# A change to a kernel

A Trainium2 kernel in raw Bass for eight cores. Each change is traced through the code before it is run; then its result is given, and at the end why.

## The inputs

From the reference program:

~~~python
D_MODEL = 1024
BATCH = 1
SEQ = 512
DEPTH = 2
N_MIXERS = 2
N_LAYERS_A = (DEPTH + N_MIXERS - 1) // N_MIXERS
N_LAYERS_B = DEPTH // N_MIXERS
D_FF = 2816
FFN_RESIDUAL_SCALE = 0.5
N_SUBLAYER_NORMS = 6
SGU_DIM = 2 * D_MODEL
SGU_GROUPS = 8
SGU_GROUP_DIM = SGU_DIM // SGU_GROUPS
CHUNK = 128
CONV_DIM = D_MODEL
CONV_WIDTH = 31
EPS = 1e-6
kernel_name = "hybrid_sgu_conformer_conv_macaron"
_drawn_inputs = setup_inputs
def setup_inputs(seed: int = 0) -> dict:
    key = jax.random.key(seed)
    ks = jax.random.split(key, 18)
    f32 = jnp.float32
    nrm = lambda k, shape, scale: (jax.random.normal(k, shape, f32) * scale).astype(f32)
    x = jax.random.normal(ks[0], (BATCH, SEQ, D_MODEL), f32)
    norm_g = 1.0 + nrm(ks[1], (DEPTH, N_SUBLAYER_NORMS, D_MODEL), 0.05)
    ff_w_gate = nrm(ks[2], (DEPTH, 2, D_MODEL, D_FF), D_MODEL ** -0.5)
    ff_w_up = nrm(ks[3], (DEPTH, 2, D_MODEL, D_FF), D_MODEL ** -0.5)
    ff_w_down = nrm(ks[4], (DEPTH, 2, D_FF, D_MODEL), D_FF ** -0.5)
    sgu_w_in = nrm(ks[5], (N_LAYERS_A, D_MODEL, 2 * SGU_DIM), D_MODEL ** -0.5)
    sgu_ln_g = 1.0 + nrm(ks[6], (N_LAYERS_A, SGU_DIM), 0.05)
    sgu_ln_b = nrm(ks[7], (N_LAYERS_A, SGU_DIM), 0.02)
    sgu_w_spatial = nrm(ks[8], (N_LAYERS_A, SGU_GROUPS, CHUNK, CHUNK), CHUNK ** -0.5)
    sgu_b_spatial = 1.0 + nrm(ks[9], (N_LAYERS_A, SGU_GROUPS, CHUNK), 0.1)
    sgu_w_out = nrm(ks[10], (N_LAYERS_A, SGU_DIM, D_MODEL), SGU_DIM ** -0.5)
    conv_w_pw1 = nrm(ks[11], (N_LAYERS_B, D_MODEL, 2 * CONV_DIM), D_MODEL ** -0.5)
    conv_w_dw = nrm(ks[12], (N_LAYERS_B, CONV_WIDTH, CONV_DIM), CONV_WIDTH ** -0.5)
    conv_b_dw = nrm(ks[13], (N_LAYERS_B, CONV_DIM), 0.02)
    conv_ln_g = 1.0 + nrm(ks[14], (N_LAYERS_B, CONV_DIM), 0.05)
    conv_ln_b = nrm(ks[15], (N_LAYERS_B, CONV_DIM), 0.02)
    conv_w_pw2 = nrm(ks[16], (N_LAYERS_B, CONV_DIM, D_MODEL), CONV_DIM ** -0.5)
    return {
        "x": x, "norm_g": norm_g,
        "ff_w_gate": ff_w_gate, "ff_w_up": ff_w_up, "ff_w_down": ff_w_down,
        "sgu_w_in": sgu_w_in, "sgu_ln_g": sgu_ln_g, "sgu_ln_b": sgu_ln_b,
        "sgu_w_spatial": sgu_w_spatial, "sgu_b_spatial": sgu_b_spatial, "sgu_w_out": sgu_w_out,
        "conv_w_pw1": conv_w_pw1, "conv_w_dw": conv_w_dw, "conv_b_dw": conv_b_dw,
        "conv_ln_g": conv_ln_g, "conv_ln_b": conv_ln_b, "conv_w_pw2": conv_w_pw2,
    }
def setup_inputs(seed=0):
    import zlib
    import numpy as np
    out = dict(_drawn_inputs(seed))
    spreads = {}
    factors = {'sgu_ln_b': 6.467, 'conv_ln_b': 5.229}
    for name, (base, spread) in spreads.items():
        noise = np.random.default_rng([zlib.crc32(name.encode()), seed]).standard_normal(out[name].shape)
        drawn = base * np.exp(spread * noise) if base else spread * noise
        out[name] = __import__('jax').numpy.asarray(drawn.astype(out[name].dtype))
    for name, factor in factors.items():
        out[name] = (out[name] * factor).astype(out[name].dtype)
    return out
~~~

## The kernel

This version passes the check below. Parts that the changes do not touch are left out, as marked.

~~~python
from contextlib import ExitStack
import numpy as np
import concourse.bass as bass
from concourse import mybir
F32 = mybir.dt.float32
F32R = mybir.dt.float32r
ACT = mybir.ActivationFunctionType
ALU = mybir.AluOpType
P = 128
CORES = 8
SEQ = 512
D_MODEL = 1024
KT = D_MODEL // P
# ... lines 14 to 17 left out
GROUPS = 8
GD = SGU_DIM // GROUPS
CHUNK = 128
# ... lines 21 to 23 left out
OWN = SEQ // CORES
BEFORE = 32
MID = BEFORE + OWN
SLOTS = 192
BAND = 32
STRIPS = P // BAND
M, L = (0, 1, 2), (1, 2)
X = (4, 5)
XS = slice(BAND * X[0], BAND * (X[-1] + 1))
WIDE = 512
SLABS = 4
PIECE = SLABS * WIDE
HALF = WIDE // 2
Y_WIDE = D_MODEL // STRIPS
# ... lines 38 to 40 left out
QUARTER = HALF // STRIPS
TAIL = TAIL_STEPS * QUARTER
KIND, SUPERS, OUT_BANDS, OUT_CHUNKS, PRE, POST = range(6)
SUBS = [("ffn", [(n, X) for n in FFN_SUPERS], X, (3, 4, 4), 0, 1),
        ("sgu", [((0, 1, 2, 3), X), ((4, 5, 6, 7), M)], M, (4, 4), 2, 3),
        ("ffn", [(n, M) for n in FFN_SUPERS], M, (3, 4, 4), 4, 5),
        ("ffn", [(n, M) for n in FFN_SUPERS], M, (3, 4, 4), 6, 7),
# ... lines 48 to 53 stand in the diff
PIECES = []
for q, sub in enumerate(SUBS):
    PIECES += [("in", q, s, half) for steps, _ in sub[SUPERS] for half in range(2) for s in steps]
    PIECES += [("out", q, j) for j in range(N_OUT[q])]
PLACE = {piece: n for n, piece in enumerate(PIECES)}
RING = 16
SPLIT = PIECES[:PLACE["in", 1, 4, 0]]
# ... lines 61 to 67 left out
        at = slot_of(piece)
# ... lines 69 to 77 left out
SLOT_USERS = slot_users()
# ... lines 79 to 103 left out
    if phase in WHOLE_BANKS and unit in WHOLE_BANKS[phase]:
# ... lines 105 to 115 left out
    steps, bands = SUBS[q][SUPERS][n]
# ... lines 117 to 119 left out
    for q, sub in enumerate(SUBS):
# ... lines 121 to 131 left out
DVE_TAPS, ACT_TAPS, OWN_TAPS = range(0, 11), range(11, 21), range(21, TAPS)
# ... lines 133 to 152 left out
    def at(self, event):
        return self.sem, self.count[event]
    def now(self, event):
        assert self.events[self.raised] == event, (self.events[self.raised], event)
        self.raised += 1
        return self.sem
def build_trunk(nc, x_in, params, spatial, causal, sgu_gain_shift, sgu_bias, weights, out):
    with ExitStack() as ctx:
# ... lines 161 to 165 left out
        def sb(name, shape, dt=F32, at=None):
            n = 4 * int(np.prod(shape[1:]))
            return nc.alloc_sbuf_tensor_at(name, shape, dt, offset=region(n) if at is None else at)
        x_fm = sb("x_fm", [P, KT, SLOTS])
        xs = sb("xs", [P, KT, SLOTS])
        sq = sb("sq", [P, KT, SLOTS])
        add_x = sb("add_x", [P, KT, BAND])
# ... lines 173 to 177 left out
        mid_at = region(4 * max(FT * (2 * P + 2 * BAND), (6 + 3 + 3) * WIDE + ST * MID,
# ... lines 179 to 181 left out
        h_x = sb("h_x", [P, FT, 2 * BAND], at=mid_at + 8 * FT * P)
        h_fm = sb("h_fm", [P, FT, MID], at=mid_at)
        v = sb("v", [P, STRIPS, WIDE], at=mid_at)
        v_x = sb("v_x", [P, len(X), WIDE], at=mid_at + 4 * STRIPS * WIDE)
        u = sb("u", [P, 3, WIDE], at=mid_at + 4 * 6 * WIDE)
        gated = sb("gated", [P, 3, WIDE], at=mid_at + 4 * 9 * WIDE)
        g_fm = sb("g_fm", [P, ST, MID], at=mid_at + 4 * 12 * WIDE)
        conv_in = sb("conv_in", [P, KT, MID], at=mid_at)
        conv_y = sb("conv_y", [P, KT, OWN], at=mid_at + 4 * KT * MID)
        conv_sq = sb("conv_sq", [P, KT, OWN], at=mid_at + 4 * KT * (MID + OWN))
        z_fm = sb("z_fm", [P, KT, OWN], at=mid_at + 4 * KT * (MID + 2 * OWN))
# ... lines 193 to 198 stand in the diff
        ln_inv = sb("ln_inv", [P, OWN], at=ln_at + 4 * OWN)
        gate = sb("gate", [P, 2, HALF])
        h_at = region(4 * 6 * HALF)
        h = sb("h", [P, 6, HALF], at=h_at)
        y = sb("y", [P, 3, Y_WIDE], at=h_at)
        y_w = sb("y_w", [P, D_MODEL], at=h_at + 4 * 2 * Y_WIDE)
        w_mix = sb("w_mix", [P, GROUPS, MID])
        mask = sb("mask", [P, MID])
        w_mix_x = sb("w_mix_x", [P, STRIPS, len(X), 2, BAND])
        w_spatial_x = sb("w_spatial_x", [P, len(X), 2, BAND])
        mask_x = sb("mask_x", [P, len(X), BAND])
# ... lines 210 to 218 left out
        same_token = sb("same_token", [P, BAND])
        par = sb("par", [P, N_PARAM])
        eps = sb("eps", [P, 1])
        four_eps = sb("four_eps", [P, 1])
# ... lines 223 to 226 left out
        y_ms = sb("y_ms", [P, 6])
# ... lines 228 to 246 left out
        bank = [ctx.enter_context(nc.psum_tensor(f"bank{i}", [P, WIDE], F32)) for i in range(8)]
# ... lines 248 to 251 left out
        def col(c):
            return slice(c, c + 1)
        def strip(g):
            return slice(BAND * g, BAND * (g + 1))
        def tokens(band, n=1):
            return slice(BAND * band, BAND * (band + n))
        def gain_row(row):
            return gains[:, row, :].rearrange("p (k o) -> p k o", o=1).broadcast_to([P, KT, BAND])
        def sums(phase, unit):
            return bank[bank_of(phase, unit)]
# ... lines 262 to 269 left out
        def turned_y(phase, band):
            return sums(phase, band)[:, Y_WIDE:2 * Y_WIDE]
# ... lines 272 to 279 left out
        def sem(name):
            return ctx.enter_context(nc.semaphore(name))
# ... lines 282 to 290 left out
        const_ready = Signal(sem("const_ready"), ["eps", "four_eps", "ones", "zero", "ident", "w_mix_x"])
        masked = Signal(sem("masked"), ["whole"] + [(g, n) for g in range(STRIPS) for n in range(len(X))])
        squared = Signal(sem("squared"), [(0, w) for w in (0, 1, "four", "two", "one")]
                         + [(q, unit, w) for q in range(1, len(SUBS)) for unit in (["w"] if q == 1 else []) + list(SUBS[q - 1][OUT_BANDS])
# ... lines 295 to 300 left out
        rooted = Signal(sem("rooted"), [e for q in range(len(SUBS)) for e in [("pre", q)]
                                        + ([("v",), ("vx",)] if is_kind(q, "sgu") else []) + ([("conv", b) for b in range(len(L))] if is_kind(q, "conv") else [])
                                        + ([("post", q, "w")] if q == 0 else []) + [("post", q, band) for band in SUBS[q][OUT_BANDS]]])
        y_w_scaled = Signal(sem("y_w_scaled"), range(2))
        y_scaled = Signal(sem("y_scaled"), out_bands)
        act_tap = Signal(sem("act_tap"), ACT_TAPS)
        conv_act = Signal(sem("conv_act"), [("squares", b) for b in range(len(L))] + [("z", b, k) for b in range(len(L)) for k in range(KT)])
        token_ready = Signal(sem("token_ready"), ["same"])
        lo_done = Signal(sem("lo_done"), hi_done.events)
        x_lo_done = Signal(sem("x_lo_done"), x_hi_done.events)
        xs_first = Signal(sem("xs_first"), range(KT))
        h_lo_done = Signal(sem("h_lo_done"), h_hi_done.events)
        w_step = Signal(sem("w_step"), [("stats", 0), ("stats", 1), "mv", "ms", "inv"] + [("x", k) for k in range(KT)] + ["xs"])
        rows_kept = Signal(sem("rows_kept"), ["rows"])
        made = Signal(sem("made"), [e for e in in_units if not is_kind(e[0][1], "sgu")])
        pre_scaled = Signal(sem("pre_scaled"), range(len(SUBS)))
# ... lines 317 to 323 stand in the diff
        shifted = Signal(sem("shifted"), [(band, n) for band in M for n in range(2)])
        u_step = Signal(sem("u_step"), [(band, w) for band in M for w in ("gain", "shift")])
        mix_step = Signal(sem("mix_step"), [(band, w) for band in M for w in ("mul", "add")])
        dve_tap = Signal(sem("dve_tap"), DVE_TAPS)
        own_tap = Signal(sem("own_tap"), [(j, w) for j in OWN_TAPS for w in ("mul", "add")])
        conv_dve = Signal(sem("conv_dve"), [(w, b) for words in (["sum"], ["mean", "centred"], ["var"], ["inv", "scaled"])
                                            for b in range(len(L)) for w in words])
        used = Signal(sem("used"), PIECES)
        parts_used = Signal(sem("parts_used"), SPLIT_SLABS)
        filled = Signal(sem("filled"), [(phase, band) for phase in BASE for band in bands_of(phase)[:-1] if phase[0] != "mix"])
# ... lines 334 to 336 left out
        y_moment = Signal(sem("y_moment"), out_bands)
        y_turned = Signal(sem("y_turned"), out_bands)
# ... lines 339 to 362 left out
        def complete(phase, band):
            if phase[0] == "mix":
                return mixed.at(band)
            if band not in bands_of(phase):
                return parts_used.at((("in", phase[1], band[1], 1) if phase[0] == "in" else ("out", 0, N_OUT[0] - 1), SLABS - 1))
            if band != bands_of(phase)[-1]:
                return filled.at((phase, band))
            if phase[0] == "out":
                return used.at(("out", phase[1], N_OUT[phase[1]] - 1))
            return used.at(("in", phase[1], SUBS[phase[1]][SUPERS][phase[2]][0][-1], 1))
# ... lines 373 to 398 left out
        def _(sp):
            for n, piece in enumerate(PIECES):
                if n in (0, SLAB_PIECES):
                    half = n // SLAB_PIECES
                    tiles = slice(half * SLABS, (half + 1) * SLABS)
                    sp.dma_start(x_fm[:, tiles, :], x_in[:, tiles, :]).then_inc(x_loaded[half], 16)
# ... lines 405 to 411 left out
                before = SLOT_USERS[piece][0]
                if before is not None and slot_of(piece) >= SPLIT_RING and before in SPLIT_SET:
                    sp.wait_ge(*parts_used.at((before, SLABS - 1)))
                elif before is not None:
                    sp.wait_ge(*used.at(before))
# ... lines 417 to 478 left out
        def _(act):
            act.dma_start(par[:, 0:O_DW_B], params[:, 0:O_DW_B]).then_inc(par_loaded, 16)
            act.preload_act_table(ACT.Sqrt)
            def pre_root_of(q):
                act.wait_ge(*turn_done.at(("stat", q)))
                n = len(PRE_UNITS[q])
                act.activation(pre_root[:, 0:n], turn_bank(("stat", q))[:, 0:n], ACT.Sqrt, scale=1.0 / D_MODEL,
                               bias=eps[:]).then_inc(rooted.now(("pre", q)), 1)
            def function(phase, unit):
# ... lines 488 to 491 left out
                scale = pre_inv[:, pre_column(q, unit)]
                if is_kind(q, "sgu"):
# ... lines 494 to 497 left out
                    act.activation(dst, sums(phase, unit)[:], ACT.Gelu_apprx_tanh, scale=scale).then_inc(func_done.now((phase, unit)), 1)
# ... lines 499 to 503 left out
                act.activation(gated_part(gate[:, i % 2, :], phase, unit), gate_or_up(phase, unit, 0), func,
                               scale=scale).then_inc(func_done.now((phase, unit)), 1)
            def copy_turn(use):
                _, q, n, pair = use
                act.wait_ge(*turn_done.at(use))
                if use in h_hi_done.count:
                    first, many = 2 * pair[0][1], 2 * len(pair)
                    src = turn_bank(use)[:].rearrange("p (k i) -> p k i", i=P)[:, 0:many, :]
                    act.activation(h_hi[:, first:first + many, :], src, ACT.Copy).then_inc(h_hi_done.now(use), 1)
                    return
                if is_kind(q, "sgu"):
                    src = turn_bank(use)[:].rearrange("p (k i) -> p k i", i=BAND)
                    act.activation(g_fm[:, :, tokens(pair[0])], src, ACT.Copy).then_inc(turn_copied.now(use), 1)
                    return
                steps, many = SUBS[q][SUPERS][n][0], len(pair)
# ... lines 519 to 521 left out
                act.activation(dst, src, ACT.Copy).then_inc(turn_copied.now(use), 1)
            def hi(n, between=None):
                piece = SPLIT[n]
                for j in range(SLABS):
# ... lines 526 to 532 left out
                    act.activation(w_part(w_hi, piece)[:, at], raw(piece)[:, at], ACT.Copy).then_inc(hi_done.now((piece, j)), 1)
            def x_hi_of(q, k):
# ... lines 535 to 538 left out
                act.activation(x_hi[:, k, :], x_fm[:, k, 0:P], ACT.Copy, scale=gains[:, SUBS[q][PRE], k:k + 1]).then_inc(x_hi_done.now((q, k)), 1)
            def first_ffn():
# ... lines 541 to 565 left out
                act.preload_act_table(ACT.Sqrt)
                act.wait_ge(*w_step.at("ms"))
                act.activation(w_root[:], w_ms[:], ACT.Sqrt, scale=4.0, bias=four_eps[:]).then_inc(rooted.now(("post", 0, "w")), 1)
                act.wait_ge(*w_step.at("inv"))
                for n in range(2):
                    act.activation(y_w[:, n * WIDE:(n + 1) * WIDE], sums(("out", 0), ("y", n))[:], ACT.Copy,
                                   scale=w_inv[:]).then_inc(y_w_scaled.now(n), 1)
# ... lines 573 to 578 left out
            def output(q):
                ffn = is_kind(q, "ffn")
                phase = ("out", q)
                bands = SUBS[q][OUT_BANDS]
                def root(band):
                    act.wait_ge(*y_moment.at((q, band)))
                    act.activation(post_root[:, col(bands.index(band))], square_root_column(phase, band), ACT.Sqrt,
                                   scale=1.0 if ffn else 1.0 / STRIPS, bias=four_eps[:] if ffn else eps[:]).then_inc(rooted.now(("post", q, band)), 1)
                def scaled(band):
                    pos = bands.index(band)
# ... lines 589 to 598 stand in the diff
                    scaled(band)
                    if q == 0:
                        hi(PLACE["in", 1, X.index(band), 0] + PARTS_AT - 1)
            def scaled_taps():
                act.wait_ge(*turn_copied.at(("turn", 4, 0, pairs(M)[-1])))
                act.wait_ge(conv_loaded, 16)
                for n, j in enumerate(ACT_TAPS):
                    if n >= TAP_SLOTS:
                        act.wait_ge(*tap_added.at(ACT_TAPS[n - TAP_SLOTS]))
                    for k in range(KT):
                        ins = act.activation(tap_act[:, n % TAP_SLOTS, k, :], conv_in[:, k, CONV_AT + j:CONV_AT + j + OWN], ACT.Copy,
                                             scale=dw[:, k, j:j + 1])
                    ins.then_inc(act_tap.now(j), 1)
            act.wait_ge(par_loaded, 16)
            act.wait_ge(*const_ready.at("four_eps"))
            first_ffn()
            for q, sub in enumerate(SUBS):
# ... lines 616 to 619 left out
                if is_kind(q, "sgu"):
                    for s in range(2, 2 * STRIPS - PARTS_AT):
# ... lines 622 to 624 left out
                for n, (steps, bands) in enumerate(sub[SUPERS]):
                    if is_kind(q, "sgu") and n == 1:
                        act.preload_act_table(ACT.Sqrt)
                        act.wait_ge(*v_step.at("mv"))
                        act.activation(v_root[:], v_mv[:, 1:2], ACT.Sqrt, bias=eps[:]).then_inc(rooted.now(("v",)), 1)
                        act.wait_ge(*turn_done.at(("moment", 1)))
                        act.activation(vx_root[:], turn_bank(("moment", 1))[:, 0:len(X)], ACT.Sqrt, scale=1.0 / STRIPS,
                                       bias=eps[:]).then_inc(rooted.now(("vx",)), 1)
# ... lines 633 to 637 left out
                if is_kind(q, "conv"):
# ... lines 639 to 643 left out
                    for b in range(len(L)):
                        act.wait_ge(*conv_dve.at(("var", b)))
                        act.activation(ln_root[:, strip(b)], ln_sum[:, 1, strip(b)], ACT.Sqrt, scale=1.0 / D_MODEL,
                                       bias=eps[:]).then_inc(rooted.now(("conv", b)), 1)
                    act.preload_act_table(ACT.Silu)
                    for b in range(len(L)):
                        act.wait_ge(*conv_dve.at(("scaled", b)))
                        for k in range(KT):
                            act.activation(z_fm[:, k, strip(b)], conv_y[:, k, strip(b)], ACT.Silu, scale=cln_g[:, k:k + 1],
                                           bias=cln_b[:, k:k + 1]).then_inc(conv_act.now(("z", b, k)), 1)
# ... lines 654 to 656 left out
        def _(dve):
            def pre_inverse(q):
                n = len(PRE_UNITS[q])
                dve.wait_ge(*rooted.at(("pre", q)))
                dve.reciprocal(pre_inv[:, 0:n], pre_root[:, 0:n]).then_inc(pre_scaled.now(q), 1)
            def gate_product(phase, unit):
# ... lines 663 to 666 left out
                dve.scalar_tensor_tensor(out=gated_part(h[:, i % 6, :], phase, unit), in0=gate_or_up(phase, unit, 1),
                                         scalar=pre_inv[:, pre_column(phase[1], unit)], in1=gated_part(gate[:, i % 2, :], phase, unit),
                                         op0=ALU.mult, op1=ALU.mult).then_inc(made.now((phase, unit)), 1)
# ... lines 670 to 683 left out
            def x_lo_of(q, k):
                dve.wait_ge(*x_hi_done.at((q, k)))
                dve.scalar_tensor_tensor(out=x_lo[:, k, :], in0=x_fm[:, k, 0:P], scalar=gains[:, SUBS[q][PRE], k:k + 1],
                                         in1=x_hi[:, k, :].bitcast(F32), op0=ALU.mult, op1=ALU.subtract).then_inc(x_lo_done.now((q, k)), 1)
            def h_lo_after(n, i, rest=False):
                uses = [use for use in turns_of(0, n) if use in h_lo_done.count]
                for use in uses[i:] if rest else uses[i:i + 1]:
                    first, many = 2 * use[3][0][1], 2 * len(use[3])
# ... lines 692 to 695 left out
            def first_ffn():
# ... lines 697 to 699 left out
                def of_bands(tiles):
                    for k in tiles:
                        dve.tensor_scalar(xs[:, k, XS], x_fm[:, k, XS], gains[:, SUBS[0][PRE], k:k + 1], None, ALU.mult).then_inc(xs_first.now(k), 1)
# ... lines 703 to 729 left out
            def whole_output():
                for n in range(2):
                    dve.wait_ge(*complete(("out", 0), ("y", n)))
                    dve.bn_stats(out=w_stats[:, n, :], in_=sums(("out", 0), ("y", n))[:]).then_inc(w_step.now(("stats", n)), 1)
                dve.wait_ge(*w_step.at(("stats", 1)))
                dve.bn_aggr(out=w_mv[:], in_=w_stats[:].rearrange("p n s -> p (n s)")).then_inc(w_step.now("mv"), 1)
                dve.wait_ge(*w_step.at("mv"))
                dve.scalar_tensor_tensor(out=w_ms[:], in0=w_mv[:, 0:1], scalar=w_mv[:, 0:1], in1=w_mv[:, 1:2],
                                         op0=ALU.mult, op1=ALU.add).then_inc(w_step.now("ms"), 1)
                dve.wait_ge(*rooted.at(("post", 0, "w")))
                dve.reciprocal(w_inv[:], w_root[:]).then_inc(w_step.now("inv"), 1)
                y_moments(0, X[0])
                for k in range(KT):
# ... lines 743 to 745 left out
                    dve.scalar_tensor_tensor(out=x_fm[:, k, 0:P], in0=turned, scalar=gains[:, SUBS[0][POST], k:k + 1], in1=x_fm[:, k, 0:P],
                                             op0=ALU.mult, op1=ALU.add).then_inc(w_step.now(("x", k)), 1)
# ... lines 748 to 750 left out
                y_moments(0, X[1])
                lo(PLACE["in", 1, 0, 0] + PARTS_AT - 1)
                post_inverse(0, X[1])
                new_x(0, X[0])
                new_x(0, X[1])
# ... lines 756 to 758 left out
                gain = gains[:, SUBS[1][PRE], :].rearrange("p (k o) -> p k o", o=1).broadcast_to([P, KT, MID])
                dve.tensor_tensor(xs[:, :, mid], x_fm[:, :, mid], gain, ALU.mult).then_inc(w_step.now("xs"), 1)
                for s in range(2, 2 * STRIPS - PARTS_AT + 1):
                    lo(PLACE["in", 1, 0, 0] + s + PARTS_AT - 1)
            def y_moments(q, band):
                pos = SUBS[q][OUT_BANDS].index(band)
                dve.wait_ge(*complete(("out", q), band))
                dve.bn_stats(out=y_stats[:, pos, :], in_=sums(("out", q), band)[:, 0:Y_WIDE]).then_inc(y_step.now((q, band, "stats")), 1)
                dve.wait_ge(*y_step.at((q, band, "stats")))
                dve.bn_aggr(out=y_mv[:, pos, :], in_=y_stats[:, pos, :]).then_inc(y_step.now((q, band, "mv")), 1)
                dve.wait_ge(*y_step.at((q, band, "mv")))
                dve.scalar_tensor_tensor(out=y_ms[:, col(pos)], in0=y_mv[:, pos, 0:1], scalar=y_mv[:, pos, 0:1], in1=y_mv[:, pos, 1:2],
                                         op0=ALU.mult, op1=ALU.add).then_inc(y_step.now((q, band, "ms")), 1)
            def post_inverse(q, band):
                pos = SUBS[q][OUT_BANDS].index(band)
                dve.wait_ge(*rooted.at(("post", q, band)))
# ... lines 775 to 803 stand in the diff
                    if 1 <= n < many - 1:
                        new_x(q, bands[n - 1])
                    post_inverse(q, bands[n])
                    if n + 1 < many:
                        y_moments(q, bands[n + 1])
                for band in bands[-2:]:
                    new_x(q, band)
            def v_moments():
                for s in range(STRIPS):
                    dve.wait_ge(*func_done.at((("in", 1, 0), ("w", s))))
                    dve.bn_stats(out=v_stats[:, s, :], in_=v[:, s, :]).then_inc(v_step.now(("stats", s)), 1)
                dve.wait_ge(*v_step.at(("stats", STRIPS - 1)))
                dve.bn_aggr(out=v_mv[:], in_=v_stats[:].rearrange("p n s -> p (n s)")).then_inc(v_step.now("mv"), 1)
                for i, band in enumerate(X):
                    dve.wait_ge(*func_done.at((("in", 1, 0), band)))
                    dve.bn_stats(out=vx_stats[:, i, :], in_=v_x[:, i, :]).then_inc(v_step.now((band, "stats")), 1)
                    dve.wait_ge(*v_step.at((band, "stats")))
                    dve.bn_aggr(out=vx_mv[:, i, :], in_=vx_stats[:, i, :]).then_inc(v_step.now((band, "mv")), 1)
                dve.wait_ge(*rooted.at(("v",)))
                dve.reciprocal(v_inv[:], v_root[:]).then_inc(v_step.now("inv"), 1)
                dve.wait_ge(*v_step.at("inv"))
                for s in range(STRIPS):
                    dve.tensor_scalar(v[:, s, :], v[:, s, :], v_mv[:, 0:1], v_inv[:], ALU.subtract, ALU.mult).then_inc(v_step.now(("norm", s)), 1)
                dve.wait_ge(*turn_done.at(("moment", 0)))
                dve.tensor_scalar(vx_mean[:], turn_bank(("moment", 0))[:, 0:len(X)], 1.0 / STRIPS, None, ALU.mult).then_inc(v_step.now("mean"), 1)
# ... lines 829 to 831 left out
                dve.tensor_tensor(vx_off[:], vx_off[:], vx_off[:], ALU.mult).then_inc(v_step.now("square"), 1)
                dve.wait_ge(*v_step.at("square"))
                dve.tensor_tensor(vx_mv[:, :, 1], vx_mv[:, :, 1], vx_off[:], ALU.add).then_inc(v_step.now("var"), 1)
                shifts(0)
                dve.wait_ge(*rooted.at(("vx",)))
                dve.reciprocal(vx_inv[:], vx_root[:]).then_inc(v_step.now("x_inv"), 1)
                dve.wait_ge(*v_step.at("x_inv"))
                for i, band in enumerate(X):
                    dve.tensor_scalar(v_x[:, i, :], v_x[:, i, :], vx_mean[:, col(i)], vx_inv[:, col(i)], ALU.subtract,
                                      ALU.mult).then_inc(v_step.now((band, "norm")), 1)
            def shifts(band):
                dve.wait_ge(*rows_kept.at("rows"))
                dve.wait_ge(*parts_used.at((SPLIT[-1], SLABS - 1)))
                for n in range(2):
                    at = slice(n * GD, (n + 1) * GD)
                    dve.tensor_scalar(u_shift[:, band, at], sgu_shift[:, at], rowsum[:, band, n:n + 1], s_bias[:, band, n:n + 1], ALU.mult,
                                      ALU.add).then_inc(shifted.now((band, n)), 1)
            def scaled_u(band):
                dve.wait_ge(*func_done.at((("in", 1, 1), band)))
                dve.tensor_tensor(gated[:, band, :], u[:, band, :], sgu_gain[:], ALU.mult).then_inc(u_step.now((band, "gain")), 1)
                dve.wait_ge(*shifted.at((band, 1)))
                dve.tensor_tensor(u[:, band, :], u[:, band, :], u_shift[:, band, :], ALU.mult).then_inc(u_step.now((band, "shift")), 1)
            def gating(band):
                dve.wait_ge(*mixed.at(band))
                dve.wait_ge(*u_step.at((band, "gain")))
                dve.tensor_tensor(gated[:, band, :], sums(("mix", 1), band)[:], gated[:, band, :], ALU.mult).then_inc(mix_step.now((band, "mul")), 1)
                dve.wait_ge(*u_step.at((band, "shift")))
                dve.wait_ge(*mix_step.at((band, "mul")))
                dve.tensor_tensor(gated[:, band, :], gated[:, band, :], u[:, band, :], ALU.add).then_inc(mix_step.now((band, "add")), 1)
            def convolution():
# ... lines 862 to 865 left out
                for n, j in enumerate(OWN_TAPS):
                    dve.tensor_tensor(tap_own[:, n % 2], conv_in[:, :, CONV_AT + j:CONV_AT + j + OWN], tap_weight(j),
                                      ALU.mult).then_inc(own_tap.now((j, "mul")), 1)
                    taken = tap_products(taken, 1)
                    dve.wait_ge(*own_tap.at((j, "mul")))
                    if n:
                        dve.wait_ge(*own_tap.at((OWN_TAPS[n - 1], "add")))
                    before = conv_y[:] if n else dw_b.broadcast_to([P, KT, OWN])
                    dve.tensor_tensor(conv_y[:], tap_own[:, n % 2], before, ALU.add).then_inc(own_tap.now((j, "add")), 1)
                    taken = tap_products(taken, 1)
                dve.wait_ge(*tap_added.at(SUM_ORDER[-1]))
                dve.wait_ge(*own_tap.at((OWN_TAPS[-1], "add")))
                summed = turn_bank(("taps",))[:].rearrange("p (k n) -> p k n", n=OWN)
                for b in range(len(L)):
                    dve.tensor_tensor(conv_y[:, :, strip(b)], summed[:, :, strip(b)], conv_y[:, :, strip(b)], ALU.add).then_inc(conv_dve.now(("sum", b)), 1)
                for b in range(len(L)):
                    channel_sum(0, b, "mean")
                    dve.wait_ge(*conv_dve.at(("mean", b)))
                    dve.scalar_tensor_tensor(out=conv_y[:, :, strip(b)], in0=on_tiles(ln_sum[:, 0, strip(b)]), scalar=-1.0 / D_MODEL,
                                             in1=conv_y[:, :, strip(b)], op0=ALU.mult, op1=ALU.add).then_inc(conv_dve.now(("centred", b)), 1)
                for b in range(len(L)):
                    channel_sum(1, b, "var")
                for b in range(len(L)):
                    dve.wait_ge(*rooted.at(("conv", b)))
                    dve.reciprocal(ln_inv[:, strip(b)], ln_root[:, strip(b)]).then_inc(conv_dve.now(("inv", b)), 1)
                    dve.wait_ge(*conv_dve.at(("inv", b)))
                    dve.tensor_tensor(conv_y[:, :, strip(b)], conv_y[:, :, strip(b)], on_tiles(ln_inv[:, strip(b)]), ALU.mult).then_inc(conv_dve.now(("scaled", b)), 1)
            def channel_sum(n, b, word):
                dve.wait_ge(*turn_done.at(("channels", n, b)))
                tiles = turn_bank(("channels", n, b))[:, 0:HALF].rearrange("p (k i) -> p i k", i=BAND)
                dve.tensor_reduce(ln_sum[:, n, strip(b)], tiles, mybir.AxisListType.X, ALU.add).then_inc(conv_dve.now((word, b)), 1)
            def tap_weight(j):
                return dw[:, :, j:j + 1].broadcast_to([P, KT, OWN])
            def on_tiles(ap):
                return ap.rearrange("p (o n) -> p o n", o=1).broadcast_to([P, KT, BAND])
            def tap_products(first, n):
                last = min(first + n, len(DVE_TAPS))
# ... lines 903 to 936 left out
        def _(pe):
# ... lines 938 to 944 left out
            def wait_sums(phase, band):
                before = stay_before(phase, band)
                if before:
                    pe.wait_ge(*emptied(*before))
            def in_tile(q, n, half, j, band):
                steps, bands = SUBS[q][SUPERS][n]
                phase, k, last = ("in", q, n), SLABS * half + j, band == bands[-1]
# ... lines 952 to 1045 left out
            def turn(use):
                _, q, n, pair = use
                wait_turn_bank(use)
                if is_kind(q, "sgu"):
                    pe.wait_ge(*mix_step.at((pair[0], "add")))
# ... lines 1051 to 1076 left out
            def out_tiles(q, j, band):
                phase, piece = ("out", q), ("out", q, j)
                bands = SUBS[q][OUT_BANDS]
# ... lines 1080 to 1083 left out
                for kk in range(2):
                    kt = 2 * j + kk
                    for g in range(STRIPS):
                        at = kk * D_MODEL + g * Y_WIDE
                        ins = pe.matmul(sums(phase, band)[strip(g), 0:Y_WIDE], out_operand(q, kt, band), raw(piece)[:, at:at + Y_WIDE],
# ... lines 1089 to 1093 left out
            def wait_operand(q, j, band):
                if is_kind(q, "ffn"):
                    n = next(n for n, (steps, _) in enumerate(SUBS[q][SUPERS]) if j in steps)
                    pair = next(pair for pair in turn_pairs(q, n) if band in pair)
                    pe.wait_ge(*turn_copied.at(("turn", q, n, pair)))
                elif is_kind(q, "sgu"):
                    pe.wait_ge(*turn_copied.at(("turn", q, 1, (band,))))
                else:
                    pe.wait_ge(*conv_act.at(("z", band - 1, 2 * j + 1)))
# ... lines 1103 to 1108 stand in the diff
            def turn_back(q, band):
                pe.wait_ge(*y_scaled.at((q, band)))
                pos = SUBS[q][OUT_BANDS].index(band)
                to = turned_y(("out", q), band).rearrange("p (g m i) -> p m g i", g=STRIPS, i=BAND)
                for m in range(2):
                    ins = pe.transpose(to[:, m], y[:, pos, m * P:(m + 1) * P], ident[:])
                ins.then_inc(y_turned.now((q, band)), 1)
            def v_moment(n):
                use = ("moment", n)
                wait_turn_bank(use)
                pe.wait_ge(*v_step.at("var" if n else (X[-1], "mv")))
                for g in range(STRIPS):
                    ins = pe.matmul(turn_bank(use)[strip(g), 0:len(X)], same_token[:], vx_mv[:, :, n], start=True, stop=True)
                ins.then_inc(turn_done.now(use), 1)
            def mix(to):
                wait_sums(("mix", 1), to)
                if to == 0:
                    pe.wait_ge(*masked.at(masked.events[-1]))
                    pe.wait_ge(*v_step.at(("norm", STRIPS - 1)))
                    pe.wait_ge(*v_step.at((X[-1], "norm")))
                for n in range(2):
                    ins = mix_products(sums(("mix", 1), to), to, n, slice(n * GD, (n + 1) * GD), False)
                ins.then_inc(mixed.now(to), 1)
            def add_taps():
                wait_turn_bank(("taps",))
                for n, j in enumerate(SUM_ORDER):
# ... lines 1135 to 1174 left out
            def first_ffn():
# ... lines 1176 to 1183 left out
                for n, many in enumerate(SUBS[0][OUT_CHUNKS]):
                    pieces = range(at, at + many)
                    at += many
# ... lines 1187 to 1194 left out
                            out_tiles(0, j, band)
                        if at == N_OUT[0] and band == X[0]:
                            whole_back(0)
                            whole_back(1)
                mean_square(0, X[0])
            def first_super(q):
# ... lines 1201 to 1211 stand in the diff
                in_chunk(q, 0, 1, nothing, nothing)
            def first_v(i):
                if i == 0:
                    turn_back(0, X[0])
                    mean_square(0, X[1])
                if i == 1:
                    turn_back(0, X[1])
# ... lines 1219 to 1227 stand in the diff
                def after(pos):
                    before(pos)
                    if pos >= 1 and len(bands) > 2:
                        mean_square(q, bands[pos - 1])
                out_chunk(q, pieces, middle, after)
# ... lines 1233 to 1239 stand in the diff
                for n, many in enumerate(SUBS[q][OUT_CHUNKS]):
                    pieces = range(at, at + many)
                    at += many
                    after = first_after if n == 0 else nothing
                    if n == len(SUBS[q][OUT_CHUNKS]) - 1:
                        last_out_chunk(q, pieces, after)
                    else:
# ... lines 1247 to 1287 left out
def slots_of(core):
    chunk, second = divmod(core, 2)
    own = np.arange(core * OWN, (core + 1) * OWN)
    if second:
        before, earlier = own[0] - BEFORE + np.arange(BEFORE), np.arange(chunk * CHUNK, own[0] - BEFORE)
    elif chunk:
        before, earlier = own[0] - BEFORE + np.arange(BEFORE), np.arange((chunk - 1) * CHUNK, own[0] - BEFORE)
    else:
        before, earlier = np.full(BEFORE, -1), np.arange(0)
# ... lines 1297 to 1306 left out
def kernel(x, norm_g, ff_w_gate, ff_w_up, ff_w_down, sgu_w_in, sgu_ln_g, sgu_ln_b, sgu_w_spatial, sgu_b_spatial,
# ... lines 1308 to 1313 left out
    def ffn(i, n):
# ... lines 1315 to 1330 left out
    for core in range(CORES):
# ... lines 1332 to 1342 left out
        bias = np.zeros((MID, GROUPS), b_spatial.dtype)
        mid_there = there[:MID]
        bias[mid_there] = b_spatial[:, slots[:MID][mid_there] % CHUNK].T
# ... lines 1346 to 1354 left out
    tokens = [np.asarray(r.results[core]["out"]).transpose(2, 1, 0) for core in range(CORES)]
    return np.concatenate(tokens).reshape(1, SEQ, D_MODEL)
~~~

## The check

Each version is built for the chip and then run in the instruction-level simulator with its race detector on. The run must end, and the outputs must be finite and agree with the reference within bounds. A version can fail by a data race, a semaphore race, a deadlock, NaN or inf, wrong values, a read of memory that it has not written, or a refusal by the build. The simulator fills memory that was never written with NaN and refuses most reads of bytes that still belong to an earlier tile.

## Change 1, to the kernel above

~~~diff
--- before.py
+++ after.py
@@ -48,6 +48,8 @@
         ("conv", [((0, 1, 2, 3), M)], L, (4,), 8, 9),
         ("ffn", [(n, L) for n in FFN_SUPERS], L, (4, 3, 2, 1, 1), 10, 11)]
 LAST = len(SUBS) - 1
+LATE = tuple(q for q, sub in enumerate(SUBS) if sub[OUT_BANDS] == L)
+LATE_BANKS = (4, 5)
 N_IN = [sum(len(steps) for steps, _ in sub[SUPERS]) for sub in SUBS]
 N_OUT = [sum(sub[OUT_CHUNKS]) for sub in SUBS]
 FIRST_ROW = [sum(2 * N_IN[p] + N_OUT[p] for p in range(q)) for q in range(len(SUBS))]
@@ -193,6 +195,9 @@
         taps_at = mid_at + 4 * KT * (MID + 3 * OWN)
         tap_dve = sb("tap_dve", [P, TAP_SLOTS, KT, OWN], at=taps_at)
         tap_act = sb("tap_act", [P, TAP_SLOTS, KT, OWN], at=taps_at + 4 * TAP_SLOTS * KT * OWN)
+        add_late = sb("add_late", [P, len(L), KT, BAND], at=taps_at)
+        late_root = sb("late_root", [P, len(L), BAND], at=taps_at + 4 * len(L) * KT * BAND)
+        late_inv = sb("late_inv", [P, len(L), BAND], at=taps_at + 4 * len(L) * (KT + 1) * BAND)
         ln_at = taps_at + 8 * TAP_SLOTS * KT * OWN
         ln_sum = sb("ln_sum", [P, 2, OWN], at=ln_at + 8 * OWN)
         ln_root = sb("ln_root", [P, OWN], at=ln_at)
@@ -317,7 +322,7 @@
         y_step = Signal(sem("y_step"), [(q, band, w) for q, band in out_bands for w in ("stats", "mv", "ms")])
         post_scaled = Signal(sem("post_scaled"), out_bands)
         x_step = Signal(sem("x_step"), [(q, band, w) for q, band in out_bands
-                                        for w in ("gain", "x") + (("xs",) if q < LAST else ())])
+                                        for w in ("gain",) + (("scale",) if q in LATE else ()) + ("x",) + (("xs",) if q < LAST else ())])
         v_step = Signal(sem("v_step"), [("stats", s) for s in range(STRIPS)] + ["mv"] + [(band, w) for band in X for w in ("stats", "mv")]
                         + ["inv"] + [("norm", s) for s in range(STRIPS)] + ["mean", "off", "square", "var", "x_inv"]
                         + [(band, "norm") for band in X])
@@ -589,10 +594,24 @@
                     act.wait_ge(*post_scaled.at((q, band)))
                     act.activation(y[:, pos, :], sums(phase, band)[:, 0:Y_WIDE], ACT.Copy,
                                    scale=post_inv[:, col(pos)]).then_inc(y_scaled.now((q, band)), 1)
-                if q == LAST:
-                    for step in (root, scaled):
+                def copied(band):
+                    act.wait_ge(*y_step.at((q, band, "stats")))
+                    act.activation(y[:, bands.index(band), :], sums(phase, band)[:, 0:Y_WIDE], ACT.Copy).then_inc(y_scaled.now((q, band)), 1)
+                def late_root_of(band):
+                    pos = bands.index(band)
+                    act.wait_ge(*y_moment.at((q, band)))
+                    act.activation(late_root[:, pos], bank[LATE_BANKS[pos]][:, 0:BAND], ACT.Sqrt,
+                                   scale=1.0 if ffn else 1.0 / STRIPS, bias=four_eps[:] if ffn else eps[:]).then_inc(rooted.now(("post", q, band)), 1)
+                if q in LATE:
+                    if q == LAST:
                         for band in bands:
-                            step(band)
+                            copied(band)
+                        for band in bands:
+                            late_root_of(band)
+                        return
+                    for band in bands:
+                        copied(band)
+                        late_root_of(band)
                     return
                 for band in bands:
                     root(band)
@@ -775,29 +794,42 @@
                 dve.reciprocal(post_inv[:, col(pos)], post_root[:, col(pos)]).then_inc(post_scaled.now((q, band)), 1)
             def new_x(q, band):
                 at = tokens(band)
-                if q == LAST and band != SUBS[q][OUT_BANDS][0]:
-                    dve.wait_ge(*x_step.at((q, SUBS[q][OUT_BANDS][0], "x")))
                 dve.wait_ge(*y_turned.at((q, band)))
                 dve.tensor_tensor(add_x[:], turned_y(("out", q), band).rearrange("p (k i) -> p k i", i=BAND), gain_row(SUBS[q][POST]),
                                   ALU.mult).then_inc(x_step.now((q, band, "gain")), 1)
                 dve.wait_ge(*x_step.at((q, band, "gain")))
                 dve.tensor_tensor(x_fm[:, :, at], x_fm[:, :, at], add_x[:], ALU.add).then_inc(x_step.now((q, band, "x")), 1)
+                next_operand(q, band)
+            def next_operand(q, band):
+                at = tokens(band)
                 if q < LAST:
                     dve.wait_ge(*x_step.at((q, band, "x")))
                     dve.tensor_tensor(xs[:, :, at], x_fm[:, :, at], gain_row(SUBS[q + 1][PRE]), ALU.mult).then_inc(x_step.now((q, band, "xs")), 1)
+            def late_x(q, band):
+                at, pos = tokens(band), SUBS[q][OUT_BANDS].index(band)
+                dve.wait_ge(*y_turned.at((q, band)))
+                dve.tensor_tensor(add_late[:, pos], turned_y(("out", q), band).rearrange("p (k i) -> p k i", i=BAND), gain_row(SUBS[q][POST]),
+                                  ALU.mult).then_inc(x_step.now((q, band, "gain")), 1)
+                dve.wait_ge(*rooted.at(("post", q, band)))
+                dve.reciprocal(late_inv[:, pos], late_root[:, pos]).then_inc(post_scaled.now((q, band)), 1)
+                dve.wait_ge(*x_step.at((q, band, "gain")))
+                dve.wait_ge(*post_scaled.at((q, band)))
+                dve.tensor_tensor(add_late[:, pos], add_late[:, pos], on_tiles(late_inv[:, pos]), ALU.mult).then_inc(x_step.now((q, band, "scale")), 1)
+                dve.wait_ge(*x_step.at((q, band, "scale")))
+                dve.tensor_tensor(x_fm[:, :, at], x_fm[:, :, at], add_late[:, pos], ALU.add).then_inc(x_step.now((q, band, "x")), 1)
+                next_operand(q, band)
             def output(q):
                 bands = SUBS[q][OUT_BANDS]
                 many = len(bands)
                 if q == LAST:
-                    for step in (y_moments, post_inverse, new_x):
+                    for step in (y_moments, late_x):
                         for band in bands:
                             step(q, band)
                     return
-                if many == 2:
+                if q in LATE:
                     for band in bands:
                         y_moments(q, band)
-                        post_inverse(q, band)
-                        new_x(q, band)
+                        late_x(q, band)
                     return
                 y_moments(q, bands[0])
                 for n in range(many):
@@ -1103,6 +1135,10 @@
             def mean_square(q, band):
                 pe.wait_ge(*y_step.at((q, band, "ms")))
                 pos = SUBS[q][OUT_BANDS].index(band)
+                if q in LATE:
+                    pe.matmul(bank[LATE_BANKS[pos]][:, 0:BAND], y_ms[:, col(pos)].broadcast_to([P, P]), same_token[:], start=True,
+                              stop=True).then_inc(y_moment.now((q, band)), 1)
+                    return
                 for g in range(STRIPS):
                     ins = pe.matmul(square_root_column(("out", q), band)[strip(g)], same_token[:], y_ms[:, col(pos)], start=True, stop=True)
                 ins.then_inc(y_moment.now((q, band)), 1)
@@ -1201,11 +1237,10 @@
                 bands = SUBS[q - 1][OUT_BANDS]
                 *_, before, last = bands
                 def middle():
-                    if len(bands) > 2:
-                        turn_back(q - 1, before)
+                    turn_back(q - 1, last if q - 1 in LATE else before)
                     mean_square(q - 1, last)
                 def after(pos):
-                    if pos == 0:
+                    if pos == 0 and q - 1 not in LATE:
                         turn_back(q - 1, last)
                 in_chunk(q, 0, 0, middle, after)
                 stat(q)
@@ -1219,9 +1254,8 @@
             def last_out_chunk(q, pieces, before):
                 bands = SUBS[q][OUT_BANDS]
                 def middle(pos, n):
-                    if len(bands) == 2 and q != LAST and pos == 1 and n == 1:
+                    if q in LATE and q != LAST and pos == 1 and n == 1:
                         mean_square(q, bands[0])
-                    if len(bands) == 2 and q != LAST and pos == 1 and n == 2:
                         turn_back(q, bands[0])
                     if pos >= 2 and n == len(pieces) // 2 - 1:
                         turn_back(q, bands[pos - 2])
@@ -1233,7 +1267,6 @@
                 if q == LAST:
                     for band in bands:
                         mean_square(q, band)
-                    for band in bands:
                         turn_back(q, band)
             def out_chunks(q, first_after):
                 at = 0
~~~

### Trace

1. The diff, hunk by hunk.
 - `LATE` and `LATE_BANKS = (4, 5)` are added.
 - `add_late`, `late_root` and `late_inv` are placed at `taps_at`, over `tap_dve`.
 - `x_step` gains a "scale" event for late sublayers.
 - ACT: `copied` and `late_root_of` replace `root`/`scaled` for late sublayers.
 - DVE: `new_x` is split, `late_x` is added, and `output` is rerouted.
 - PE: `mean_square` writes bank 4 or 5 for late sublayers. `first_super`, `last_out_chunk` and the final loop change their order of `turn_back` and `mean_square`.

2. Which sublayers are late? Those with output bands L = (1, 2): conv is q=4 and the final ffn is q=5, so `LATE` = (4, 5) and `LAST` = 5. Both are two-band, so the old `many == 2` test also selected q=0 (bands X), if it reached `output`. For q=0, DVE's `whole_output` does its own work and ACT's `output(0)` still falls through to `root`/`scaled`. In `last_out_chunk` the old test was `len(bands) == 2`, but q=0 has its own loop in PE's `first_ffn`. No sublayer loses its path.

3. SBUF space. `add_late` is 2·8·32·4 = 2048 bytes at `taps_at`. `late_root` is 256 bytes at +2048 and `late_inv` is 256 bytes at +4·2·9·32 = +2304, ending at +2560. The tap area is 8·TAP_SLOTS·8·64 = 4096·TAP_SLOTS bytes, so even one slot holds them, and `ln_root` starts beyond. No new region is taken.

4. Do these bytes still have users? `taps_at` = `mid_at` + 4·8·(96+192) = `mid_at`+9216. `z_fm` runs from +7168 to +9216 and stops there. In q=5, `h_fm` is 22·96·4 = 8448 bytes from `mid_at` (FT = 2816/128 = 22) and ends earlier. `h_x`, `v`, `u`, `gated` and `g_fm` belong to q=0 and q=1. Tap readers are PE's `add_taps`; DVE waits `tap_added.at(SUM_ORDER[-1])` before the sum, long before `late_x(4, 1)`. ACT's first `late_root` write follows `y_moment`, which follows DVE's `ms` of q=4. The overlay is ordered.

5. Reuse between q=4 and q=5. ACT's `late_root[:, 0]` in q=5 could overwrite what q=4's reciprocal reads. That reciprocal raises `post_scaled`, DVE waits on it, then come "scale", "x" and "xs"; PE waits for the operand of q=5 and the chain runs through out(5), `ms` and `y_moment`. `add_late` is last read by the "x" add, and `next_operand` waits on "x". Closed.

6. Arithmetic. `pe.matmul(bank[...][:, 0:BAND], y_ms[:, col(pos)].broadcast_to([P, P]), same_token[:])` computes lhsT.T @ rhs: out[m, i] = Σ_p y_ms[p]·same_token[p, i] for every m. The old form gave the same sum down partitions; now each partition holds 32 tokens' moments along the free axis, which suits feature-major `turned_y`. The root keeps the scales: for ffn 1.0 with `four_eps`, giving 2·rms and hence the 0.5 residual factor; for conv 1/4 with `eps`. Scaling after the transpose is equivalent because the scale is per token, and `on_tiles(late_inv[:, pos])` gives [P, 8, 32], matching `add_late[:, pos]`. The gain multiply commutes.

7. Operand legality. Stationary [128, 128] with step 0, moving [128, 32], output 128 bytes per partition in one bank, all fp32. DVE's gain multiply has one PSUM input, `turned_y`; the other is SBUF. Reciprocal and the other operations are SBUF only. All start in quadrant 0. Nothing illegal appears.

8. The y bank. `copied` reads columns 0:256 on ACT after `y_step.at((q, band, "stats"))`. `bn_stats` is DVE's only read of those columns and itself followed `complete`, so ACT meets neither DVE nor PE there. PE transposes into columns 256:512 only after `y_scaled`; DVE reads after `y_turned`. Under the Trainium skill's PSUM page two engines in one bank and quadrant collide whatever the columns, and each pair here is separated by a semaphore. The moment no longer shares this bank, so `mean_square` before or after `turn_back` is harmless.

9. y over h. `y` lies at `h_at`. For q=5, `copied` writes after out(5) is complete for its band, so all transposes of `h` were copied. For q=4, band 2's `y[:, 1]` is read by `turn_back(4, 2)`, now in `middle`, before `stat(5)`; `gate_product` needs `pre_inv`, which follows that stat on PE. Closed.

10. Signal order. q=4 on DVE: stats, mv, ms for band 1, then gain, post_scaled, scale, x, xs, then band 2. q=5: both moments, then gain, scale, x for each. Each matches its own list. ACT raises `y_scaled` as 1, 2 and `rooted` as 1, 2; PE raises `y_moment` and `y_turned` as 1, 2. `now` would assert otherwise.

11. Deadlock, q=4. PE at `pos == 1 and n == 1` does `mean_square(4, 1)` needing `ms`, then `turn_back(4, 1)` needing ACT's `copied(1)`, which needs only stats. ACT's `late_root_of(1)` is met by that moment; `late_x(1)` then runs; DVE does band 2's moments; ACT does `copied(2)`; PE's `middle` of `in_chunk(5, 0, 0)` does `turn_back(4, 2)`, then `mean_square(4, 2)`. `late_x(2)` yields xs, needed only by band 2's tiles. The placement of `middle` in `in_chunk` is left out, but `mean_square` for the last band already stood there. q=5: copies need only stats, so PE's moment and transpose per band always proceed. No cycle.

12. Banks 4 and 5. `bank_of` and `turn_bank` are left out, so who holds these banks is not printed. Earlier readers: DVE's precede `ms` in its queue, and ACT's precede through func, made and turn copies. Later writers: in(5) tiles for a band need its xs, and xs follows `rooted`, hence ACT's read of the moment. If in(5, 0) used bank 4 for band 1 and 5 for band 2, that order still holds. An open sum in bank 4 or 5 would have its bits cleared by `start=True`, but no printed line shows one, and out(4) with two bands leaves room.

13. Forecast. The riskiest new access is the `mean_square` write into banks 4 and 5 with no bank wait of its own; its earlier users are ordered through `y_step` "ms", and later ones through `rooted` before "xs". The unseen bank map is the remaining risk. Arithmetic, overlay, counts and wait chains all close, so the version is expected to pass.

Verdict before the run: it passes the check (chance of passing: 77 in 100).

### Result

The version passed the check. It also gave the right result on a Trainium2 chip.

## Why change 1 passed

A near version failed with a data race:

~~~text
PsumBankConflict: PSUM bank conflict (core 0): Activation READ(bank0) and the earlier DVE READ(bank0) both use PSUM bank 0, partitions 0-31, and nothing orders them: the earlier instruction is DVE instruction #413 and engine Activation is only synchronized with DVE instructions through #412.
Prior Instruction I-2336 : DVE BNStats wait:S[filled]>=28 out=[dt.float32@y_stats_101_set:[[36, 128], [1, 6]]] in=[dt.float32@bank0_set:[[512, 128], [1, 256]]]  update:S[y_step]++1
Current Instruction I-1450 : ACT Activation wait:S[filled]>=28 out=[dt.float32@y_80_set:[[768, 128], [1, 256]]] in=[dt.float32@bank0_set:[[512, 128], [1, 256]], 0, 1, 0] func=ActivationFunctionType.Copy  update:S[y_scaled]++1
~~~

From that version to this one:

~~~diff
--- before.py
+++ after.py
@@ -596,5 +596,5 @@
                                    scale=post_inv[:, col(pos)]).then_inc(y_scaled.now((q, band)), 1)
                 def copied(band):
-                    act.wait_ge(*complete(phase, band))
+                    act.wait_ge(*y_step.at((q, band, "stats")))
                     act.activation(y[:, bands.index(band), :], sums(phase, band)[:, 0:Y_WIDE], ACT.Copy).then_inc(y_scaled.now((q, band)), 1)
                 def late_root_of(band):
@@ -1145,6 +1145,4 @@
             def turn_back(q, band):
                 pe.wait_ge(*y_scaled.at((q, band)))
-                if q in LATE:
-                    pe.wait_ge(*y_step.at((q, band, "stats")))
                 pos = SUBS[q][OUT_BANDS].index(band)
                 to = turned_y(("out", q), band).rearrange("p (g m i) -> p m g i", g=STRIPS, i=BAND)
@@ -1257,8 +1255,7 @@
                 bands = SUBS[q][OUT_BANDS]
                 def middle(pos, n):
-                    if q in LATE and q != LAST and pos == 1 and n == 0:
-                        turn_back(q, bands[0])
                     if q in LATE and q != LAST and pos == 1 and n == 1:
                         mean_square(q, bands[0])
+                        turn_back(q, bands[0])
                     if pos >= 2 and n == len(pieces) // 2 - 1:
                         turn_back(q, bands[pos - 2])
@@ -1270,6 +1267,6 @@
                 if q == LAST:
                     for band in bands:
+                        mean_square(q, band)
                         turn_back(q, band)
-                        mean_square(q, band)
             def out_chunks(q, first_after):
                 at = 0
~~~

The weakest place is the bank that holds a late sublayer's output. `copied` on ACT and `bn_stats` in `y_moments` on DVE both read columns `0:Y_WIDE` of `sums(("out", q), band)`. Both depend only on the finished product, and the new copy no longer waits for the moment, so nothing else separates the two reads.

The line that does is `act.wait_ge(*y_step.at((q, band, "stats")))`: ACT starts after DVE's increment for that very read.

In the near version `copied` waited on `complete(phase, band)`. The message shows both instructions with `wait:S[filled]>=28`, DVE `BNStats` and ACT `Copy` reading bank0, partitions 0-31, with ACT synchronized with DVE only through #412 while the read is #413.

The rule is in the message and in the Trainium skill's PSUM page: two engines may not be in one bank and quadrant together, reads against reads included.

The moved wait also covers `turn_back`: `y_scaled` now implies that `bn_stats` has finished, so the wait dropped there is not missed. The moment goes to `bank[LATE_BANKS[pos]]`, outside this bank as far as the printed lines show; `bank_of` is left out. The simulator pass supports that, and the chip run gave the right result.

The trace in hindsight. The forecast was right. Step 8 decided it: it ordered `copied` behind `bn_stats` through "stats", the very wait that `copied` lacked in the near version.

Step 8 speaks of columns 0:256, where `bn_stats` is DVE's only read; DVE's other read in that bank, of `turned_y`, is ordered by `y_turned`, as the step goes on to say.

Step 12 rested on left-out lines, `bank_of` and `turn_bank`, and its "out(4) with two bands leaves room" was a guess. Step 11 leaned on the unprinted `in_chunk`. The pass shows no conflict in banks 4 and 5 and no deadlock in that run.

To carry over. When a PSUM read on ScalarE is moved ahead of a chain that ran through VectorE, check that it still waits for VectorE's read of the same bank and quadrant. Waiting for the matmul alone leaves two reads that can collide.
